# A change to a kernel

A Trainium2 kernel in Tile. Each change is traced through the code before it is run; then its result is given, and at the end why.

## The inputs

From the reference program:

~~~python
D_MODEL = 1024
BATCH = 1
SEQ = 512
DEPTH = 2
DEC_BATCH = 1
DEC_SEQ = 256
PAST_LEN = 128
N_MIXERS = 3
D_FF = 2816
NORM_EPS = 1e-6
HG_HEADS = 8
HG_KDIM = D_MODEL // HG_HEADS
HG_VDIM = D_MODEL // HG_HEADS
HG_CHUNK = 64
SW_HEADS = 16
SW_KV_HEADS = 4
SW_HEAD_DIM = D_MODEL // SW_HEADS
SW_WINDOW = 128
SW_BLOCK = 128
ROPE_THETA = 500000.0
ROPE_DIMS = SW_HEAD_DIM // 4
GRID_W = 64
NA_HEADS = 16
NA_HEAD_DIM = D_MODEL // NA_HEADS
NA_MAX_ROWS = 8
NA_COLS = 16
NA_QCOLS = 16
NA_KSPAN = NA_QCOLS + NA_COLS
N_LAYERS_A = len(range(0, DEPTH, N_MIXERS))
N_LAYERS_B = len(range(1, DEPTH, N_MIXERS))
N_LAYERS_C = len(range(2, DEPTH, N_MIXERS))
kernel_name = "hybrid_hgrn2_swa_natten_macaron_encoder"
F32 = jnp.float32
_drawn_inputs = setup_inputs
def setup_inputs(seed: int = 0) -> dict:
    key = jax.random.key(seed)
    ks = jax.random.split(key, 20)
    D = D_MODEL
    nrm = lambda k, shape, s: jax.random.normal(k, shape, F32) * s
    return {
        "x_prompt": nrm(ks[0], (BATCH, SEQ, D), 1.0),
        "x_sample": nrm(ks[1], (DEC_BATCH, DEC_SEQ, D), 1.0),
        "norm_g": 1.0 + nrm(ks[2], (DEPTH, 3, D), 0.02),
        "final_norm_g": 1.0 + nrm(ks[3], (D,), 0.02),
        "ffn_w1": nrm(ks[4], (DEPTH, 2, D, 2 * D_FF), D ** -0.5),
        "ffn_w2": nrm(ks[5], (DEPTH, 2, D_FF, D), D_FF ** -0.5),
        "hg_w_in": nrm(ks[6], (N_LAYERS_A, D, 5 * D), D ** -0.5),
        "hg_w_o": nrm(ks[7], (N_LAYERS_A, HG_HEADS * HG_VDIM, D), (HG_HEADS * HG_VDIM) ** -0.5),
        "hg_g_norm": 1.0 + nrm(ks[8], (N_LAYERS_A, HG_HEADS * HG_VDIM), 0.02),
        "hg_lb": nrm(ks[9], (2, DEPTH, HG_HEADS * HG_KDIM), 0.5),
        "sw_w_qkv": nrm(ks[10], (N_LAYERS_B, D, (SW_HEADS + 2 * SW_KV_HEADS) * SW_HEAD_DIM), D ** -0.5),
        "sw_w_o": nrm(ks[11], (N_LAYERS_B, SW_HEADS * SW_HEAD_DIM, D), (SW_HEADS * SW_HEAD_DIM) ** -0.5),
        "sw_sinks": nrm(ks[12], (N_LAYERS_B, SW_HEADS), 0.5),
        "na_w_qkv": nrm(ks[13], (N_LAYERS_C, D, 3 * NA_HEADS * NA_HEAD_DIM), D ** -0.5),
        "na_w_o": nrm(ks[14], (N_LAYERS_C, NA_HEADS * NA_HEAD_DIM, D), (NA_HEADS * NA_HEAD_DIM) ** -0.5),
        "na_rpb": nrm(ks[15], (N_LAYERS_C, NA_HEADS, 2 * NA_MAX_ROWS - 1, 2 * NA_COLS - 1), 0.1),
    }
def setup_inputs(seed=0):
    import zlib
    import numpy as np
    out = dict(_drawn_inputs(seed))
    spreads = {}
    factors = {'final_norm_g': 27.012,
     'hg_g_norm': 50.97,
     'sw_sinks': 200.0,
     'sw_w_qkv': 5.433,
     'sw_w_o': 5.441}
    for name, (base, spread) in spreads.items():
        noise = np.random.default_rng([zlib.crc32(name.encode()), seed]).standard_normal(out[name].shape)
        drawn = base * np.exp(spread * noise) if base else spread * noise
        out[name] = __import__('jax').numpy.asarray(drawn.astype(out[name].dtype))
    for name, factor in factors.items():
        out[name] = (out[name] * factor).astype(out[name].dtype)
    return out
~~~

## The kernel

This version passes the check below. Parts that the changes do not touch are left out, as marked.

~~~python
import itertools
import math
from contextlib import ExitStack, nullcontext
import concourse.bass as bass
import concourse.tile as tile
from concourse import mybir
from concourse._compat import with_exitstack
F32 = mybir.dt.float32
F32R = mybir.dt.float32r
U8 = mybir.dt.uint8
AF = mybir.ActivationFunctionType
ALU = mybir.AluOpType
AX = mybir.AxisListType
P = 128
D = 1024
DFF = 2816
NC = D // P
NF = DFF // P
TA, TB = 512, 256
T = TA + TB
NBLK = T // P
EPS = 1e-6
HEADS = 8
LEVELS = 7
KV = 4
# ... lines 26 to 29 left out
SEQS = ((0, TA), (TA, TB))
H = T // 2
HB = H // P
PLAIN = 2
GROUPS = (NF - PLAIN) // 4
WBUFS = 8
RAWBUFS = 4
SLOTS = 21
RING = 1024
# ... lines 39 to 45 stand in the diff
class Trunk:
    def __init__(self, ctx, tc, consts):
        self.tc, self.nc = tc, tc.nc
        pool = lambda name, **kw: ctx.enter_context(tc.tile_pool(name=name, bufs=1, **kw))
        self.cp = pool("consts")
        self.xp = pool("xp")
        self.wp = pool("wp")
        self.tp = pool("tp")
# ... lines 54 to 59 left out
        self.queue, self.loaded, self.staged, self.held = [], [], {}, 0
        self.setup(consts)
    def name(self, s):
        self.uid += 1
        return f"{s}_{self.uid}"
    def ps(self, n=512):
        t = self.pp.tile([P, 512], F32, tag="ps", name=self.name("ps"), bufs=8)
        return t[:, :n]
    def tmp(self, n, dt=F32):
        tag, bufs, size = ("tA", 8, TA) if n > TB else ("tB", 2, TB)
        t = self.tp.tile([P, size], dt, tag=tag, name=self.name(tag), bufs=bufs)
        return t[:, :n]
    def big(self, shape, dt=F32):
        return self.ap.tile(shape, dt, tag="big", name=self.name("big"), bufs=SLOTS)
    def stat(self, n, bufs=16):
        t = self.sp.tile([P, 8], F32, tag="stat", name=self.name("stat"), bufs=bufs)
        return t[:, :n]
    def xt(self):
        return self.xp.tile([P, D], F32, tag="x", name=self.name("x"), bufs=NBLK)
    def pairs(self, tiles):
        return [[(t[:, 0, lo : lo + n], t[:, 1, lo : lo + n]) for t in tiles] for lo, n in SEQS]
    def setup(self, consts):
# ... lines 82 to 88 left out
        raw = self.tmp(P)
        nc.scalar.dma_start(raw, ident)
        self.identr = cp.tile([P, P], F32R, name="ident_r")
        nc.vector.tensor_copy(self.identr, raw)
# ... lines 93 to 95 left out
        lo = 0
# ... lines 97 to 102 left out
        nc.vector.tensor_copy(self.cols, pt)
    def load_tables(self):
        nc, cp = self.nc, self.cp
        sinks = self.consts[5]
        self.nsinks = cp.tile([P, KV * GQ], F32, name="nsinks")
# ... lines 108 to 114 stand in the diff
        t = self.big([P, 8 * RD + 3 * P])
        self.rope = t[:, : 8 * RD].rearrange("p (b i d) -> p b i d", i=2, d=RD)
        self.nc.scalar.dma_start(self.rope, self.consts[2])
        self.band = t[:, 8 * RD :]
        self.nc.scalar.dma_start(self.band, self.consts[3])
    def plan(self, key, src, shape):
        self.queue.append((key, (src,), shape, None))
    def plan_quad(self, key, srcs, shape, order):
        self.queue.append((key, srcs, shape, order))
    def into(self, out, src):
# ... lines 125 to 132 stand in the diff
            t = self.wp.tile([P, 1024], F32, tag="wr", name=self.name("wr"), bufs=RAWBUFS)
            raw = t[:, : shape[0] * shape[1]].rearrange("p (a b) -> p a b", a=shape[0])
            if len(srcs) < 4:
                src = src.rearrange("(k p) c -> p k c", p=P)
            self.last_load = self.nc.sync.dma_start(raw, src)
            raws.append(raw)
        if len(raws) == 1:
            steps = self.plain_steps(key, raws[0], shape)
        else:
            steps = self.quad_steps(key, raws, srcs, how)
        self.loaded.append((len(raws), steps))
    def wtile(self):
        return self.wp.tile([P, 1024], F32R, tag="w", name=self.name("w"), bufs=WBUFS)
    def plain_steps(self, key, raw, shape):
        def go():
            n = shape[0] * shape[1]
            hi, lo = (self.wtile()[:, :n].rearrange("p (a b) -> p a b", a=shape[0]) for _ in range(2))
            self.nc.scalar.copy(hi, raw)
            self.nc.vector.tensor_sub(lo, raw, hi.bitcast(F32))
            self.staged[key] = (hi, lo, 2)
        return [(2, go)]
    def quad_steps(self, key, raws, srcs, order):
# ... lines 155 to 157 left out
        if up:
            a11, a12, a21, a22 = (flat(t[:, h : h + 4, :]) for t in raws for h in (0, 4))
            three = [srcs[1].rearrange("(k p) c -> p k c", p=P)[:, :4, :]]
        else:
            a11, a12, a21, a22 = (flat(t) for t in raws)
            three = [srcs[2][:, i : i + 1, :] for i in range(2)]
        s3 = []
        for i, src in enumerate(three):
            t = self.wp.tile([P, 512], F32, tag="s3", name=self.name("s3"), bufs=2)
            self.last_load = nc.sync.dma_start(t.rearrange("p (a b) -> p a b", a=src.shape[1]), src)
            self.into(t, a11[:, i * 512 : (i + 1) * 512])
            s3.append(t)
        self.into(a21, a22)
        def split(name, srcs, eng=None):
# ... lines 172 to 176 left out
            n = srcs[0].shape[-1]
            for i, src in enumerate(srcs):
                h, l = (t[:, i * n : (i + 1) * n] for t in (hi, lo))
                nc.scalar.copy(h, src)
# ... lines 181 to 183 left out
        own = {"p1": [a11], "p2": [a12], "p3": [a12], "p4": [a22], "p5": [a21], "p6": [a11], "p7": s3}
        pin = self.tc.keep_in_program_order
        add = {"second": lambda: nc.vector.tensor_add(a11, a11, a21), "fourth": lambda: nc.vector.tensor_add(a12, a12, a11)}
        before = {} if up else {"p6": "second", "p3": "fourth"}
        behind = {"p5": "second", "p4": "fourth"} if up else {}
        def step(name):
            if name in before:
                pin(add[before[name]]())
            split(name, own[name], nc.gpsimd if up and name == "p5" else None)
# ... lines 193 to 199 stand in the diff
            t = self.wp.tile([P, 1024], F32, tag="wr", name=self.name("wr"), bufs=RAWBUFS)
            nc.sync.dma_start(t.rearrange("p (a b) -> p a b", a=2), src[0])
            parts = [[t], [self.tmp(512), self.tmp(512)]]
            for a, t in enumerate(parts[1]):
                self.last_load = nc.sync.dma_start(t, src[1][:, a, :])
            return parts
        a11, a12, a21, a22 = (fetch(src) for src in srcs)
        more = self.big([P, 2, 512])
        s3 = [
            [self.wp.tile([P, 512], F32, tag="s3", name=self.name("s3"), bufs=2) for _ in range(2)],
            [more[:, a, :] for a in range(2)],
        ]
        for kp in range(2):
            for a, t in enumerate(s3[kp]):
                self.last_load = nc.sync.dma_start(t, srcs[2][kp][:, a, :])
                self.into(t, a11[0][0][:, a * 512 : (a + 1) * 512] if kp == 0 else a11[1][a])
# ... lines 216 to 226 stand in the diff
            for src in own[name][kp]:
                n = src.shape[-1]
                h, l = (t[:, at : at + n] for t in (hi, lo))
                self.split(src, h, l)
# ... lines 231 to 237 stand in the diff
        steps = self.loaded[0][1]
        n, go = steps.pop(0)
        go()
        self.held += n
        if not steps:
            self.loaded.pop(0)
        while self.queue and sum(e[0] for e in self.loaded) + len(self.queue[0][1]) <= RAWBUFS:
            self.load_next()
    def take(self, key):
        while key not in self.staged:
            self.stage_next()
        return self.staged[key][:2]
    def release(self, key):
        self.held -= self.staged.pop(key)[2]
    def done(self, key):
        self.release(key)
        self.ahead()
    def ahead(self):
        while self.queue or self.loaded:
            if not self.loaded:
                self.load_next()
            if self.held + self.loaded[0][1][0][0] > WBUFS:
# ... lines 260 to 263 left out
    def run_later(self, n=1):
        for _ in range(min(n, len(self.deferred))):
            self.deferred.pop(0)()
    def mm3(self, out, a, b, first, last):
        nc = self.nc
        nc.tensor.matmul(out, a[0], b[0], start=first, stop=False)
        nc.tensor.matmul(out, a[0], b[1], start=False, stop=False)
        nc.tensor.matmul(out, a[1], b[0], start=False, stop=last)
# ... lines 272 to 274 left out
    def load_x(self, srcs):
# ... lines 276 to 278 left out
        blocks = [srcs[s][lo : lo + P, :] for s, (_, n) in enumerate(SEQS) for lo in range(0, n, P)]
# ... lines 280 to 288 left out
        order = None
        for b in range(HB):
            with self.tc.issue_after(order) if order else nullcontext():
                order = self.norm_block(b, vector=b == 1) or order
# ... lines 293 to 298 left out
        def rest():
# ... lines 300 to 319 left out
    def turn(self, half, part, row, first=False):
# ... lines 321 to 329 left out
        for m in range(4 * part, 4 * part + 4):
# ... lines 331 to 343 left out
            if feeds_ffn:
                nc.scalar.activation(self.block(part, half, m % 4), pt, AF.Copy, scale=g)
                continue
            hi, lo = (self.h[m][:, i, half * H : (half + 1) * H] for i in range(2))
            nc.scalar.activation(hi, pt, AF.Copy, scale=g)
            nc.vector.scalar_tensor_tensor(lo, pt, g, hi.bitcast(F32), ALU.mult, ALU.subtract)
        if feeds_ffn and not first:
            for kp in range(2):
                self.put(f"b{part}{half}", kp, self.tn[(part, half)][:, kp])
    def block(self, part, half, k):
        if (part, half) not in self.tn:
            self.tn[(part, half)] = self.big([P, 2, 2, H])
        return self.tn[(part, half)][:, k // 2, k % 2, :]
    def put(self, name, kp, src):
        t = self.ops[(name, kp)] = self.big([P, 2, 2, H], F32R)
        self.split(src, t[:, :, 0, :], t[:, :, 1, :])
    def operand(self, name, k, ops=None):
        t = (ops or self.ops)[(name, k // 2)]
        return t[:, k % 2, 0, :], t[:, k % 2, 1, :]
    def mix(self, b11, b12, b21, b22, put):
# ... lines 364 to 366 left out
        put("t1", b12)
        sub(b11, b11, b22)
        sub(b21, b21, b11)
        put("t4", b21)
        put("t3", b22)
        put("t2", b11)
    def sums(self):
        for kp in range(2):
            tiles = (self.tn[(i // 2, i % 2)][:, kp] for i in range(4))
# ... lines 376 to 385 stand in the diff
            self.nc.sync.dma_start(t.bitcast(F32).rearrange("p a b c -> p (a b c)"), self.kept[(name, kp)])
    xn = [None] * NBLK
    def after_block(self, b, row):
        if row is None:
            self.final_block(b)
            return
        self.norm_block(b)
        if b % HB < HB - 1:
            return
        half = b // HB
        self.later(lambda: self.turn(half, 0, row), lambda: self.turn(half, 1, row))
        if half and row != 4:
            self.later(self.sums)
    def plan_ffn(self, tag, w1, w2):
        def up(i):
            gate, up = (w1[:, c * P : (c + 1) * P] for c in (i, NF + i))
            if i < PLAIN:
                self.plan((tag, i, 0), gate, (NC, P))
                self.plan((tag, i, 1), up, (NC, P))
            else:
                self.plan_quad((tag, i), (gate, up), (NC, P), UP)
        for g in range(GROUPS):
# ... lines 408 to 410 left out
            srcs = [rows[k][:, :, c * 512 : (c + 1) * 512] for c in range(2) for k in range(2)]
            self.plan_quad((tag, "down", g), srcs, (2, 512), DOWN)
# ... lines 413 to 416 left out
    def up_plain(self, tag, j, half):
        pss = []
        for c in range(2):
            wh, wl = self.take((tag, j, c))
# ... lines 421 to 433 left out
    def product(self, key, name, src, ps, first, last):
        wh, wl = self.take((*key, name))
# ... lines 436 to 449 left out
        key = (tag, j)
# ... lines 451 to 479 left out
    def down_quad(self, tag, g, hid):
        nc = self.nc
        cols = lambda b, c: self.x[b][:, c * 512 : (c + 1) * 512]
        if g == 0:
            for i in range(HB):
                x12, x21, x22 = cols(HB + i, 0), cols(i, 1), cols(HB + i, 1)
                nc.vector.tensor_add(x12, x12, x22)
                nc.vector.tensor_sub(x21, x21, x22)
        banks = {}
        for name in DOWN:
            wh, wl = self.take((tag, "down", g, name))
            chain = {"p2": "p1", "p4": "p5", "p3": "p7"}.get(name, name)
            for i in range(HB):
# ... lines 493 to 495 left out
                sl = slice(i * P, (i + 1) * P)
# ... lines 497 to 508 left out
                x22 = cols(HB + i, 1)
                dst = {"p2": cols(i, 0), "p4": cols(i, 1), "p3": cols(HB + i, 0)}.get(name, x22)
                self.add_x(dst, ps, -0.5 if name in ("p1", "p5") else 0.5)
            self.done((tag, "down", g, name))
        if g == GROUPS - 1:
            for i in range(HB):
                x12, x21, x22 = cols(HB + i, 0), cols(i, 1), cols(HB + i, 1)
                nc.vector.tensor_sub(x12, x12, x22)
                nc.vector.tensor_add(x21, x21, x22)
    def add_x(self, x, ps, c):
        if c == 1.0:
            self.nc.vector.tensor_add(x, ps, x)
        else:
            self.nc.vector.scalar_tensor_tensor(x, ps, c, x, ALU.mult, ALU.add)
    def ffn(self, tag, next_row):
# ... lines 524 to 561 left out
        banks = {}
        def add(b, k, hid):
            sl = slice(b * P, (b + 1) * P)
            for c in range(2):
                wh, wl = self.take((tag, "last", c))
# ... lines 567 to 585 left out
    def reload_x(self, blocks=range(NBLK)):
# ... lines 587 to 592 left out
    def proj_tok(self, tag, evac):
        rest = None
        for gb in range(NBLK):
            s, b = (0, gb) if gb < 4 else (1, gb - 4)
            ps = self.ps()
            sl = slice(gb * P, (gb + 1) * P)
            for k in range(NC):
                key = (tag, k // 2)
                wh, wl = self.take(key)
# ... lines 602 to 610 left out
                if k % 2:
                    if gb == NBLK - 1:
                        self.done(key)
                    if k < NC - 1:
                        yield
            if rest:
                rest()
            rest = evac(s, b, ps)
            if rest and gb == NBLK - 1:
                self.later(rest)
            yield
    @staticmethod
    def weave(main, feed, pieces, steps=LEVELS + 1):
        used = 0
        for i, _ in enumerate(main):
            while used * steps < (i + 1) * pieces:
                used += 1
                next(feed, None)
    @staticmethod
    def drain(it):
        for _ in it:
            pass
    def lower_bounds(self, row0):
        nc = self.nc
        a = self.cols[:, row0 : row0 + 32].rearrange("p (d l h) -> p d l h", d=2, l=2)
        buf = self.cp.tile([P, 6, 2, HEADS], F32, name="lb_buf")
# ... lines 637 to 641 left out
        nc.scalar.activation(buf[:, 1:3], buf[:, 1:3], AF.Exp)
        nc.vector.tensor_add(den, e0, e1)
        nc.vector.reciprocal(den, den)
        nc.vector.tensor_mul(e0, e0, den)
# ... lines 646 to 657 stand in the diff
                ps = banks[(chain, i)]
                sl = slice(i * P, (i + 1) * P)
                for k in range(4):
                    h, l = self.operand(FACTOR[name], k)
                    wh, wl = (t[:, k % 2, :] for t in ws[k // 2])
                    for q, (x, y) in enumerate(((h, wh), (h, wl), (l, wh))):
                        nc.tensor.matmul(
                            ps,
                            x[:, sl],
                            y,
                            start=name == chain and k == 0 and q == 0,
# ... lines 669 to 679 stand in the diff
        if c0 == 0:
            if "qk" not in hd:
                hd["qk"] = self.big([P, 2, T])
            dst, func = hd["qk"][:, 0, :], AF.Copy
        else:
            if "f" not in hd:
                hd["f"] = self.big([P, 2, T])
            dst, func = hd["f"][:, 4 - c0, :], AF.Sigmoid
        for half in halves:
            ps = self.ps(H)
            for kk in range(NC):
                b = self.operand(f"b{kk // 4}{half}", kk % 4)
                self.mm3(ps, (wh[:, kk, :], wl[:, kk, :]), b, kk == 0, kk == NC - 1)
                if kk in (2, 5):
                    yield
            self.nc.scalar.activation(dst[:, half * H : (half + 1) * H], ps, func)
            if half:
                self.done(key)
            yield
    def hgrn_gates(self, h, hd):
        nc = self.nc
        qs, kd, f = hd["qk"][:, 0, :], hd["qk"][:, 1, :], hd["f"]
        q, k = (self.big([P, 2, T]) for _ in range(2))
        for d in range(2):
            fd, j = f[:, 1 - d, :], slice(h, h + 1)
            nc.vector.tensor_scalar(fd, fd, self.om_lb[:, d, j], self.lb[:, d, j], ALU.mult, ALU.add)
            nc.scalar.activation(k[:, d, :], fd, AF.Identity, bias=1.0, scale=-1.0)
# ... lines 707 to 711 left out
    def scan_scores(self, pss, lhs, rhs):
        nc = self.nc
        for b in range(NBLK):
            s, i = (0, b) if b < 4 else (1, b - 4)
            nc.tensor.matmul(pss[s][:, i * P : (i + 1) * P], lhs(b), rhs(b), start=True, stop=True)
    def hgrn_scan(self, hd, v):
        nc = self.nc
        h, qs, kd, f, q, k = (hd[n] for n in ("h", "qs", "kd", "f", "q", "k"))
        ka = self.big([P, 2, T])
        kop, A = ka[:, 0, :], ka[:, 1, :]
        totals = self.big([P, 2, T])
        blk = lambda t, b: t[:, b * P : (b + 1) * P]
        def put(level, pss):
            for s, (off, n) in enumerate(SEQS):
                dst = A[:, off : off + n]
                if level == 0:
                    nc.vector.tensor_copy(dst, pss[s])
                    continue
                nb = n // P
                m = self.masks[:, level, :].unsqueeze(1).to_broadcast([P, nb, P])
                r = lambda t: t.rearrange("p (b j) -> p b j", b=nb)
                nc.vector.copy_predicated(r(dst), m, r(pss[s]))
        def picked(t, J):
            return bass.AP(t.tensor, t.offset, [list(t.ap[0]), [2 * J, T // (2 * J)], [T + J, 2], [1, J]])
        def packed(t, J):
            return t.rearrange("p (b g j) -> p b g j", g=2, j=J)
        tot, base = f, 0
        for l in range(LEVELS):
            c, J = T >> l, 1 << l
            nc.scalar.copy(packed(kop, J), picked(k, J))
            if J <= PACKED:
                qop = self.big([P, T])
                nc.scalar.copy(packed(qop, J), picked(q, J))
            def rhs(b):
                if J <= PACKED:
                    return blk(qop, b)
                return bass.AP(
                    q.tensor, q.offset + b * P, [list(q.ap[0]), [2 * J, P // (2 * J)], [T + J, 2], [1, J]]
                )
            pss = [self.ps(n) for _, n in SEQS]
            self.scan_scores(pss, lambda b: blk(kop, b), rhs)
            put(l, pss)
            if l == 0:
                pss = [self.ps(n) for _, n in SEQS]
                self.scan_scores(pss, lambda b: blk(kd, b), lambda b: blk(qs, b))
                put(LEVELS, pss)
            part = [list(q.ap[0])]
            both = bass.AP(q.tensor, q.offset, part + [[T + J, 2], [2 * J, c // 2], [1, J]])
            t = bass.AP(tot.tensor, tot.offset + base + 1, [list(tot.ap[0]), [T - 1, 2], [2, c // 2], [0, J]])
# ... lines 761 to 766 left out
            nc.vector.tensor_mul(
                totals[:, :, nbase : nbase + c // 2], tot[:, :, base : base + c : 2], tot[:, :, base + 1 : base + c : 2]
            )
            tot, base = totals, nbase
# ... lines 771 to 778 stand in the diff
                d, b = order[half * 4 + i]
                nc.tensor.transpose(pt[:, i * P : (i + 1) * P], blk(k[:, d, :], b), self.ident)
            nc.scalar.copy(kT[:, half * 4 : half * 4 + 4, :], pt.rearrange("p (a b) -> p a b", a=4))
        vb = lambda b: v[b][:, h * P : (h + 1) * P]
        pds = []
        for half in range(2):
            pd = self.ps()
            for i in range(4):
                d, b = order[half * 4 + i]
                nc.tensor.matmul(pd[:, i * P : (i + 1) * P], kT[:, half * 4 + i, :], vb(b), start=True, stop=True)
            pds.append(pd)
        state = {}
        for d, steps in ((0, ((0, None), (1, 0), (2, 1), (4, None))), (1, ((3, None), (2, 3), (1, 2), (5, None)))):
            for b, prev in steps:
                i = order.index((d, b))
                ds = pds[d][:, (i % 4) * P : (i % 4 + 1) * P]
                if prev is None:
                    nc.scalar.copy(S[:, i, :], ds)
                else:
                    dec = totals[:, 1 - d, base + b : base + b + 1]
                    nc.vector.scalar_tensor_tensor(S[:, i, :], S[:, order.index((d, prev)), :], dec, ds, ALU.mult, ALU.add)
                state[(d, b)] = S[:, i, :]
        yield
        pos = [self.ps(n) for _, n in SEQS]
        for b in range(NBLK):
            s, i = (0, b) if b < 4 else (1, b - 4)
            o = pos[s][:, i * P : (i + 1) * P]
            terms = [(blk(A, b), vb(b))]
            if (0, b - 1) in state and b != 4:
                terms.append((blk(q[:, F, :], b), state[(0, b - 1)]))
            if (1, b + 1) in state and b != 3:
# ... lines 810 to 824 stand in the diff
            lo = c * D + h * P
# ... lines 826 to 841 stand in the diff
            for two in range(2):
                half, c = (two, one) if by_cols else (one, two)
                for i in range(2):
                    lo = half * 512 + i * 256
                    self.plan((tag, half, c, i), w_o[lo : lo + 256, c * 512 : (c + 1) * 512], (2, 512))
    def plan_swa(self, w_qkv, w_o):
        for tag, c in (("kv", D), ("q0", 0), ("q1", 512)):
            self.plan_tok(tag, w_qkv, c)
        self.plan_out("sw_o", w_o)
    def hgrn(self, lb_row, gn_row, next_row):
# ... lines 852 to 855 left out
        self.hss = self.cp.tile([P, HEADS, NBLK], F32, name="hss")
        heads = [{} for _ in range(HEADS)]
        for half in range(2):
            for n, (h, c) in enumerate(LEAD):
                for i, _ in enumerate(self.hgrn_chunk(h, heads[h], c, (half,))):
                    if half == 0 and n and i != 1:
                        self.run_later()
            self.run_later(len(self.deferred))
        vs = {}
        def vtile(b):
            if b not in vs:
                vs[b] = self.xt()
            return vs[b]
        cols = lambda b, c: vtile(b)[:, c * 512 : (c + 1) * 512]
        def evac_v(name, i, ps):
            x11, x12, x21, x22 = cols(i, 0), cols(HB + i, 0), cols(i, 1), cols(HB + i, 1)
            if name == "p1":
                nc.scalar.activation(x22, ps, AF.Copy, scale=-1.0)
            elif name == "p2":
                nc.scalar.copy(x11, ps)
            elif name == "p4":
                nc.vector.tensor_add(x21, ps, x22)
            elif name == "p3":
                nc.vector.tensor_sub(x12, ps, x22)
            elif name == "p5":
                nc.vector.tensor_sub(x22, x22, ps)
# ... lines 882 to 889 stand in the diff
        def stream():
            for h in range(1, HEADS):
                for c in (0, 3, 4):
# ... lines 893 to 910 stand in the diff
            if name == "p1":
                if i == 0:
                    gq["x22"] = wide()
                nc.scalar.activation(gq["x22"][:, i], ps, AF.Copy, scale=-1.0)
                return
            if name == "p2":
                if i == 0:
                    gq["x11"] = wide()
# ... lines 919 to 957 stand in the diff
                if half == 0:
                    uT[h] = self.big([P, 2, T], F32R)
                pt = self.ps(H)
                for i in range(HB):
                    src = vs[half * HB + i][:, h * P : (h + 1) * P]
                    nc.tensor.transpose(pt[:, i * P : (i + 1) * P], src, self.ident)
                gn = self.cols[:, gn_row + h : gn_row + h + 1]
# ... lines 965 to 989 stand in the diff
    def rotate(self, ps, heads, pos, t):
        nc = self.nc
        v = lambda t: t.rearrange("p (h d) -> p h d", d=HD)
        x, tv = v(ps), v(t)
        nc.scalar.copy(tv[:, :, RD:], x[:, :, RD:])
        c, sn = (self.rope[:, pos, i, :].unsqueeze(1) for i in range(2))
        h2 = RD // 2
        nc.vector.tensor_mul(tv[:, :, :RD], x[:, :, :RD], c.to_broadcast([P, heads, RD]))
        rv = self.tmp(heads * RD).rearrange("p (h d) -> p h d", d=RD)
        nc.vector.tensor_mul(rv[:, :, :h2], x[:, :, h2:RD], sn[:, :, :h2].to_broadcast([P, heads, h2]))
        nc.vector.tensor_mul(rv[:, :, h2:], x[:, :, :h2], sn[:, :, h2:].to_broadcast([P, heads, h2]))
        nc.vector.tensor_add(tv[:, :, :RD], tv[:, :, :RD], rv)
    def transpose_r(self, dst, src):
        self.nc.tensor.transpose(dst.bitcast(F32R), src, self.identr)
    def swa(self, next_row):
# ... lines 1005 to 1007 left out
        kT = [self.big([P, 2, T], F32R) for _ in range(KV)]
        vv = [self.big([P, 3, KV, P], F32R) for _ in range(2)]
        def put_kv(s, b, ps):
            off, n = SEQS[s]
            gb = off // P + b
            st = self.big([P, KV, 2, P], F32R)
# ... lines 1014 to 1017 left out
            nc.scalar.copy(kh[:, :, HD:], kh[:, :, :HD].bitcast(F32))
            nc.scalar.copy(kl[:, :, HD:], kl[:, :, :HD].bitcast(F32))
# ... lines 1020 to 1023 left out
            def rest():
# ... lines 1025 to 1030 left out
        self.drain(self.proj_tok("kv", put_kv))
# ... lines 1032 to 1067 left out
        wo = self.out_proj("sw_o", 0, tiles, None)
        for _ in range(8):
# ... lines 1070 to 1075 left out
        extra.append((65, lambda: split_out((1,))))
        extra += [(66 + i * 3 / 2, piece(wo)) for i in range(24)]
        extra.append((84, lambda: split_out((2,))))
        self.pipeline(list(units(range(KV))), extra)
        split_out((3,))
        self.drain(wo)
        self.drain(self.out_proj("sw_o", 1, tiles, next_row))
    def out_proj(self, tag, half, act, next_row):
        for c in range(2):
            for b in range(NBLK):
                ps = self.ps()
                sl = slice(b * P, (b + 1) * P)
                for i in range(4):
                    key = (tag, half, c, i // 2)
                    wh, wl = self.take(key)
                    t = act[half * 4 + i]
                    self.mm3(ps, (t[:, 0, sl], t[:, 1, sl]), (wh[:, i % 2, :], wl[:, i % 2, :]), i == 0, i == 3)
                    if i == 1:
                        if b == NBLK - 1:
                            self.done(key)
                        yield
                self.add_x(self.x[b][:, c * 512 : (c + 1) * 512], ps, 1.0)
                if b == NBLK - 1:
                    self.done(key)
                if half and c:
                    self.after_block(b, next_row)
                    if b >= 4:
                        self.run_later()
                elif not half and b % 2:
                    self.run_later()
# ... lines 1106 to 1130 stand in the diff
        y, r = self.big([P, D]), self.stat(1)
        nc.scalar.activation(y, self.x[b], AF.Square, accum_out=r)
        nc.scalar.activation(r, r, AF.Sqrt, bias=self.eps, scale=1.0 / D)
        nc.vector.reciprocal(r, r)
        s, row = (0, b * P) if b * P < TA else (1, b * P - TA)
        width = 512 if b == NBLK - 1 else D
        for lo in range(0, D, width):
            sl = slice(lo, lo + width)
            nc.vector.scalar_tensor_tensor(y[:, sl], self.x[b][:, sl], r, self.g_final[:, sl], ALU.mult, ALU.mult)
            nc.sync.dma_start(outs[s][row : row + P, sl], y[:, sl])
    def load_final(self):
        self.g_final = self.big([P, D])
        with self.tc.issue_after(self.last_load.ins):
            self.nc.sync.dma_start(self.g_final, self.out_args[0].partition_broadcast(P))
    def pipeline(self, units, extra):
        events = []
        def at(step, rank, *calls):
            events.append((step, rank, len(events), calls))
        for i, u in enumerate(units):
            t = 4 * i
            at(t - (3 if i else 5), 5, u.query)
            at(t - 2, 3.5, u.turn)
            for h in range(GQ):
                at(t + h // 2, 0, lambda u=u, h=h: u.scores(h))
            at(t + 2, 2, u.sink)
            for h in range(GQ):
                at(t + 1 + h // 2, 2, lambda u=u, h=h: u.exps(h))
            at(t + 2, 2, u.denominator)
            for j in range(u.nkb):
                at(t + 7 + j, 1, lambda u=u, j=j: u.probs(j))
                at(t + 9 + j, 4, lambda u=u, j=j: u.values(j))
            at(t + 8 + u.nkb, 4, u.finish)
        for step, call in extra:
            at(step, 3, call)
        for _, _, _, calls in sorted(events, key=lambda e: e[:3]):
            for c in calls:
                c()
class Unit:
    def __init__(self, k, s, b, g, q, kT, vv, of):
        self.k, self.s, self.b, self.g, self.q = k, s, b, g, q
        self.kT, self.vv, self.of = kT[g], vv, of
        self.off, n = SEQS[s]
        nb = n // P
# ... lines 1174 to 1197 left out
        ps = k.ps(self.nk)
# ... lines 1199 to 1234 left out
        hi, lo = k.tmp(512, F32R), k.tmp(512, F32R)
# ... lines 1236 to 1243 left out
        hi, lo = self.split[j]
        nc.tensor.matmul(self.po, v, hi, start=(j == 0), stop=False)
        nc.tensor.matmul(self.po, v, lo, start=False, stop=(j == self.nkb - 1))
# ... lines 1247 to 1251 left out
        lo = self.off + self.b * P
# ... lines 1253 to 1301 left out
def _shape_constants():
# ... lines 1303 to 1306 left out
    masks = np.zeros((P, LEVELS + 1, P), np.float32)
# ... lines 1308 to 1310 left out
    half = RD // 2
# ... lines 1312 to 1338 left out
def kernel(**inputs):
# ... lines 1340 to 1348 left out
    for name, a in given.items():
        arrays[f"in_{name}_dram"] = a
        args.append(nc.dram_tensor(f"in_{name}_dram", a.shape, _mybir.dt.from_np(a.dtype), kind="ExternalInput").ap())
    for i, (shape, dtype) in enumerate(_OUTS):
        dt = _mybir.dt.from_np(_np.dtype(dtype))
        args.append(nc.dram_tensor(f"out_{i}_dram", shape, dt, kind="ExternalOutput").ap())
# ... lines 1355 to 1359 left out
~~~

## The check

Each version is built for the chip and then run in the instruction-level simulator with its race detector on. The run must end, and the outputs must be finite and agree with the reference within bounds. A version can fail by a data race, a semaphore race, a deadlock, NaN or inf, wrong values, a read of memory that it has not written, or a refusal by the build. The simulator fills memory that was never written with NaN and refuses most reads of bytes that still belong to an earlier tile. Tile gives a tile its slot at its first write; tiles of one tag take their slots in the order in which the code first writes them, while other ready work may be reordered; a deadlock over slots is found when the kernel is built.

## Change 1, to the kernel above

~~~diff
--- before.py
+++ after.py
@@ -39,7 +39,6 @@
 PACKED = 1
 UP = ("p1", "p7", "p2", "p5", "p4", "p6", "p3")
 TOK = ("p1", "p2", "p7", "p6", "p5", "p4", "p3")
-GATE = ("p1", "p2", "p3", "p7", "p6", "p4", "p5")
 LEAD = ((0, 0), (0, 3), (0, 4), (1, 0))
 DOWN = ("p1", "p2", "p5", "p4", "p7", "p6", "p3")
 FACTOR = {"p1": "b00", "p2": "b10", "p3": "b11", "p4": "t4", "p5": "t1", "p6": "t2", "p7": "t3"}
@@ -108,7 +107,8 @@
         nc.scalar.dma_start(self.nsinks, sinks.partition_broadcast(P))
         nc.gpsimd.tensor_scalar(self.nsinks, self.nsinks, -1.0, 1.0, ALU.mult, ALU.mult)
     def load_masks(self):
-        raw, self.masks = self.big([P, LEVELS + 1, P]), self.big([P, LEVELS + 1, P], U8)
+        raw = self.big([P, LEVELS + 1, P])
+        self.masks = self.tp.tile([P, LEVELS + 1, P], U8, tag="tB", name=self.name("masks"), bufs=2)
         self.nc.scalar.dma_start(raw, self.consts[1])
         self.nc.gpsimd.tensor_copy(self.masks, raw)
     def load_bands(self):
@@ -125,8 +125,8 @@
         self.nc.gpsimd.dma_start(out, src, accum_op=ALU.add)
     def load_next(self):
         key, srcs, shape, how = self.queue.pop(0)
-        if how in (TOK, GATE):
-            self.loaded.append((len(srcs), self.tok_steps(key, srcs, how)))
+        if how == TOK:
+            self.loaded.append((len(srcs), self.tok_steps(key, srcs)))
             return
         raws = []
         for src in srcs:
@@ -193,7 +193,7 @@
             if name in behind:
                 pin(add[behind[name]]())
         return [(1 if up else 2, lambda name=name: step(name)) for name in order]
-    def tok_steps(self, key, srcs, order):
+    def tok_steps(self, key, srcs):
         nc = self.nc
         flat = lambda t: t.rearrange("p a b -> p (a b)")
         def fetch(src):
@@ -216,11 +216,10 @@
             for t, u in zip(a21[kp], a22[kp]):
                 self.into(t, u)
         own = {"p1": a11, "p2": a12, "p3": a12, "p4": a22, "p5": a21, "p6": a11, "p7": s3}
-        second, fourth = (a11, a21), (a12, a11)
-        sums = {"p6": (second,), "p3": (fourth,)} if order == TOK else {"p3": (second, fourth)}
+        sums = {"p6": (a11, a21), "p3": (a12, a11)}
         def step(name, kp):
-            for out, more in sums.get(name, ()):
-                for t, u in zip(out[kp], more[kp]):
+            if name in sums:
+                for t, u in zip(sums[name][0][kp], sums[name][1][kp]):
                     self.tc.keep_in_program_order(nc.vector.tensor_add(t, t, u))
             hi, lo = self.wtile(), self.wtile()
             at = 0
@@ -231,7 +230,7 @@
                 at += n
             view = lambda t: t.rearrange("p (a b) -> p a b", a=2)
             self.staged[(*key, name, kp)] = (view(hi), view(lo), 2)
-        return [(2, lambda name=name, kp=kp: step(name, kp)) for name in order for kp in range(2)]
+        return [(2, lambda name=name, kp=kp: step(name, kp)) for name in TOK for kp in range(2)]
     def stage_next(self):
         if not self.loaded:
             self.load_next()
@@ -376,10 +375,10 @@
             self.mix(*tiles, lambda name, src: self.put(name, kp, src))
     def spill_factors(self):
         self.kept = {}
-        for name in ("t3", "t2", "t4", "t1"):
+        for name in ("t3", "t2", "t1", "t4"):
             for kp in range(2):
                 t = self.kept[(name, kp)] = self.dp.tile([P, 4 * H], F32, name=self.name("kept"))
-                self.nc.sync.dma_start(t, self.ops[(name, kp)].bitcast(F32).rearrange("p a b c -> p (a b c)"))
+                self.nc.gpsimd.dma_start(t, self.ops[(name, kp)].bitcast(F32).rearrange("p a b c -> p (a b c)"))
     def reload_factor(self, name):
         for kp in range(2):
             t = self.ops[(name, kp)] = self.big([P, 2, 2, H], F32R)
@@ -646,12 +645,12 @@
         nc.vector.tensor_sub(lb, e0, e0)
         nc.vector.tensor_scalar(om, lb, -1.0, 1.0, ALU.mult, ALU.add)
         self.lb, self.om_lb = lb, om
-    def tok_quad(self, key, order, chains, evac):
-        nc = self.nc
-        banks = {}
-        for name in order:
+    def tok_quad(self, key, evac):
+        nc = self.nc
+        banks, used = {}, []
+        for name in TOK:
             ws = [self.take((*key, name, kp)) for kp in range(2)]
-            chain = chains.get(name, name)
+            chain = {"p2": "p1", "p4": "p5", "p3": "p7"}.get(name, name)
             for i in range(HB):
                 if name == chain:
                     banks[(chain, i)] = self.ps()
@@ -669,11 +668,18 @@
                             stop=k == 3 and q == 2,
                             skip_group_check=True,
                         )
+                    if k == 1:
+                        if used and i:
+                            self.done(used.pop(0))
+                        yield name, i, 0
                 evac(name, i, ps)
                 if i == HB - 1:
-                    for kp in range(2):
-                        self.done((*key, name, kp))
-                yield name, i
+                    used += [(*key, name, kp) for kp in range(2)]
+                if i == HB - 1 or (used and not i):
+                    self.done(used.pop(0))
+                yield name, i, 1
+        for k in used:
+            self.done(k)
     def hgrn_chunk(self, h, hd, c0, halves):
         key = ("hgrn", h, c0)
         wh, wl = self.take(key)
@@ -771,8 +777,9 @@
             yield
         F, Bk = 1, 0
         order = ((0, 0), (0, 1), (0, 2), (0, 4), (1, 1), (1, 2), (1, 3), (1, 5))
-        kT = self.big([P, 8, P])
-        S = self.big([P, 8, P])
+        kT = self.big([P, 12, P])
+        S = self.big([P, 12, P])
+        squares = kT[:, 8:, :], S[:, 8:10, :]
         for half in range(2):
             pt = self.ps()
             for i in range(4):
@@ -810,15 +817,14 @@
                 terms.append((blk(q[:, Bk, :], b), state[(1, b + 1)]))
             for j, (l_, r_) in enumerate(terms):
                 nc.tensor.matmul(o, l_, r_, start=(j == 0), stop=(j == len(terms) - 1))
-        squares = self.big([P, T])
         for s, (off, n) in enumerate(SEQS):
             nb = n // P
-            sq = squares[:, off : off + n]
-            nc.scalar.square(sq, pos[s])
+            sq = squares[s]
+            nc.scalar.square(sq, pos[s].rearrange("p (b j) -> p b j", b=nb))
             for b in range(nb):
                 nc.scalar.copy(vb(off // P + b), pos[s][:, b * P : (b + 1) * P])
             nc.vector.tensor_reduce(
-                self.hss[:, h, off // P : off // P + nb], sq.rearrange("p (b j) -> p b j", b=nb), AX.X, ALU.add
+                self.hss[:, h, off // P : off // P + nb], sq, AX.X, ALU.add
             )
     def plan_hgrn(self, w_in, w_o):
         def chunk(h, c):
@@ -826,16 +832,16 @@
             self.plan(("hgrn", h, c), w_in[:, lo : lo + P], (NC, P))
         for h, c in LEAD:
             chunk(h, c)
-        def quad(key, lo, order):
+        def quad(key, lo):
             rows = w_in[:, lo : lo + D].rearrange("(k m a p) c -> k m p a c", k=2, m=2, p=P)
             srcs = [[rows[k][m][:, :, c * 512 : (c + 1) * 512] for m in range(2)] for c in range(2) for k in range(2)]
-            self.plan_quad(key, srcs, None, order)
-        quad(("v",), D, TOK)
+            self.plan_quad(key, srcs, None, TOK)
+        quad(("v",), D)
         for h in range(1, HEADS):
             for c in (0, 3, 4):
                 if (h, c) not in LEAD:
                     chunk(h, c)
-        quad(("g",), 2 * D, GATE)
+        quad(("g",), 2 * D)
         self.plan_out("hg_o", w_o, True)
     def plan_out(self, tag, w_o, by_cols=False):
         for one in range(2):
@@ -882,8 +888,8 @@
             else:
                 nc.vector.tensor_add(x22, ps, x22)
         self.spill_factors()
-        for name, i in self.tok_quad(("v",), TOK, {"p2": "p1", "p4": "p5", "p3": "p7"}, evac_v):
-            if (name, i) == ("p6", HB - 1):
+        for at in self.tok_quad(("v",), evac_v):
+            if at == ("p6", HB - 1, 1):
                 self.load_masks()
                 self.hgrn_gates(0, heads[0])
         scan = lambda hd: self.hgrn_scan(hd, vs)
@@ -893,18 +899,11 @@
                     if (h, c) not in LEAD:
                         yield from self.hgrn_chunk(h, heads[h], c, range(2))
                 self.hgrn_gates(h, heads[h])
-        feed = stream()
-        lead = 4
-        for h in range(HEADS - 1):
-            pieces = 18 - (2 if h == 0 else 0) - (lead if h == HEADS - 2 else 0)
-            self.weave(scan(heads[h]), feed, pieces)
-        self.drain(feed)
         rs = self.cp.tile([P, HEADS, NBLK], F32, name="hrs")
         def rstds(part):
             r = rs[:, part * 4 : part * 4 + 4, :]
             nc.scalar.activation(r, self.hss[:, part * 4 : part * 4 + 4, :], AF.Sqrt, bias=self.eps, scale=1.0 / P)
             nc.vector.reciprocal(r, r)
-        rstds(0)
         wide = lambda: self.big([P, HB, 512])
         gq = {}
         def evac_g(name, i, ps):
@@ -919,39 +918,35 @@
                 nc.scalar.activation(gq["x11"][:, i], ps, AF.Silu)
                 return
             x22 = gq["x22"][:, i]
-            if name == "p3":
+            if name == "p5":
+                nc.vector.tensor_sub(x22, x22, ps)
                 if i == 0:
-                    gq["x12"] = wide()
-                nc.vector.tensor_sub(gq["x12"][:, i], ps, x22)
-                return
-            x12 = gq["x12"][:, i]
-            if name == "p4":
+                    gq["s22"] = wide()
+                nc.scalar.activation(gq["s22"][:, i], x22, AF.Silu)
+                gated(1, 1, i)
+            elif name in ("p4", "p3"):
+                q = "x21" if name == "p4" else "x12"
                 if i == 0:
-                    gq["x21"] = wide()
-                x21 = gq["x21"][:, i]
-                nc.vector.tensor_add(x21, ps, x22)
-                nc.scalar.activation(x21, x21, AF.Silu)
-                gated(0, 1, i)
-            elif name == "p5":
-                nc.vector.tensor_sub(x22, x22, ps)
-                nc.scalar.activation(x22, x22, AF.Silu)
-                gated(1, 1, i)
-                nc.vector.tensor_add(x12, ps, x12)
-                nc.scalar.activation(x12, x12, AF.Silu)
-                gated(1, 0, i)
+                    gq[q] = wide()
+                t = gq[q][:, i]
+                if name == "p4":
+                    nc.vector.tensor_add(t, ps, x22)
+                else:
+                    nc.vector.tensor_sub(t, ps, x22)
+                nc.scalar.activation(t, t, AF.Silu)
+                gated(int(name == "p3"), int(name == "p4"), i)
             else:
                 nc.vector.tensor_add(x22, ps, x22)
-                if name == "p6":
-                    nc.vector.tensor_sub(x12, x12, ps)
         def gated(half, part, i):
             b = half * HB + i
-            sg = gq[f"x{part + 1}{half + 1}"][:, i]
-            for j in range(4):
-                h = part * 4 + j
-                u = vs[b][:, h * P : (h + 1) * P]
-                nc.vector.scalar_tensor_tensor(
-                    u, u, rs[:, h, b : b + 1], sg[:, j * P : (j + 1) * P], ALU.mult, ALU.mult
-                )
+            sg = gq["s22" if half and part else f"x{part + 1}{half + 1}"][:, i]
+            u = vs[b][:, part * 512 : (part + 1) * 512]
+            nc.vector.tensor_mul(u, u, sg)
+        def scaled(part, blocks):
+            for b in blocks:
+                for h in range(4 * part, 4 * part + 4):
+                    u = vs[b][:, h * P : (h + 1) * P]
+                    nc.scalar.activation(u, u, AF.Copy, scale=rs[:, h, b : b + 1])
         uT = [None] * HEADS
         def turned(half, part):
             for h in range(4 * part, 4 * part + 4):
@@ -965,25 +960,37 @@
                 hi, lo = (uT[h][:, i, half * H : (half + 1) * H] for i in range(2))
                 nc.scalar.activation(hi, pt, AF.Copy, scale=gn)
                 nc.vector.scalar_tensor_tensor(lo, pt, gn, hi.bitcast(F32), ALU.mult, ALU.subtract)
-        gate = self.tok_quad(("g",), GATE, {"p2": "p1"}, evac_g)
-        next(gate)
-        self.reload_factor("t3")
-        self.weave(scan(heads[-1]), gate, 3 * HB - 1)
-        for name in ("t2", "t4", "t1"):
-            self.reload_factor(name)
+        def gate():
+            need = {"p1": "t3", "p2": "t2", "p7": "t1", "p6": "t4"}
+            for at in self.tok_quad(("g",), evac_g):
+                if at[1:] == (HB - 1, 1) and at[0] in need:
+                    self.reload_factor(need[at[0]])
+                yield at
+        feed = itertools.chain(stream(), gate())
+        for h in range(HEADS - 1):
+            self.weave(scan(heads[h]), feed, 16 if h == 0 else 18)
+        rstds(0)
+        scaled(0, range(NBLK))
+        self.weave(scan(heads[-1]), feed, 20)
         rstds(1)
-        for name, i in gate:
-            if name == "p7":
-                gated(0, 0, i)
-            elif (name, i) == ("p6", 1):
+        rest = [*range(HB, NBLK), *range(HB)]
+        for i in range(HB):
+            gated(0, 0, i)
+        for at in feed:
+            if rest:
+                scaled(1, rest[:1])
+                del rest[0]
+            if at == ("p5", 1, 0):
                 turned(0, 0)
-            elif (name, i) == ("p5", 1):
+            elif at == ("p3", 1, 0):
                 turned(0, 1)
                 self.reload_x(range(HB))
         wo = self.out_cols("hg_o", uT, next_row)
-        for _ in range(4):
+        for _ in range(2):
             next(wo)
         turned(1, 1)
+        for _ in range(2):
+            next(wo)
         turned(1, 0)
         self.reload_x(range(HB, NBLK))
         self.drain(wo)
@@ -1106,25 +1113,28 @@
                 yield
     def out_cols(self, tag, act, next_row):
         for c in range(2):
-            for b in range(NBLK):
-                ps = self.ps()
-                sl = slice(b * P, (b + 1) * P)
-                for h in range(HEADS):
-                    key = (tag, h // 4, c, h % 4 // 2)
-                    wh, wl = self.take(key)
-                    t = act[h]
-                    w = wh[:, h % 2, :], wl[:, h % 2, :]
-                    self.mm3(ps, (t[:, 0, sl], t[:, 1, sl]), w, h == 0, h == HEADS - 1)
-                    if h % 2 and b == NBLK - 1:
-                        self.done(key)
-                    if h == 3:
+            for group in ((0,), (1,), (2,), (3, 4, 5)):
+                banks = {}
+                for half in range(2):
+                    for b in group:
+                        if not half:
+                            banks[b] = self.ps()
+                        sl = slice(b * P, (b + 1) * P)
+                        for i in range(4):
+                            key = (tag, half, c, i // 2)
+                            wh, wl = self.take(key)
+                            t = act[half * 4 + i]
+                            w = wh[:, i % 2, :], wl[:, i % 2, :]
+                            self.mm3(banks[b], (t[:, 0, sl], t[:, 1, sl]), w, half + i == 0, half * i == 3)
+                            if i % 2 and b == NBLK - 1:
+                                self.done(key)
+                        if half:
+                            self.add_x(self.x[b][:, c * 512 : (c + 1) * 512], banks[b], 1.0)
+                            if c:
+                                self.after_block(b, next_row)
+                                if b >= 4:
+                                    self.run_later()
                         yield
-                self.add_x(self.x[b][:, c * 512 : (c + 1) * 512], ps, 1.0)
-                if c:
-                    self.after_block(b, next_row)
-                    if b >= 4:
-                        self.run_later()
-                yield
     def final_block(self, b):
         nc = self.nc
         outs = self.out_args[1]
~~~

### Trace

1. Hunks in order.
   - GATE is dropped, so the g projection also uses TOK.
   - `load_masks`: the mask moves from tag "big" to tag "tB" (2 slots).
   - `load_next`/`tok_steps`: the order argument goes.
   - `spill_factors`: order t3, t2, t1, t4, issued from gpsimd instead of sync.
   - `tok_quad`: fixed chains, two yields per block, staggered `done`.
   - `hgrn_scan`: kT and S grow to [P,12,P], and the squares live in their tails.
   - `plan_hgrn`: TOK for both quads.
   - `hgrn`: the gate stream is chained behind the chunk stream, with new `evac_g`, `gated`, `scaled` and an s22 tile.
   - The tail of `hgrn`: new positions for `turned`, `reload_x` and `next(wo)`.
   - `out_cols`: groups of blocks, two weight halves, PSUM banks in `banks`.

2. Mask tile. [P,8,P] U8 is 1024 bytes per partition, and a tB slot is 256 × 4 = 1024 bytes, so the tag does not grow. The mask holds one of two slots from v's p6 until the last scan's `copy_predicated`. Does any printed code in that interval need two tB tiles? `rotate` runs in swa, after the last scan; `setup` ran earlier; `tok_steps` uses `tmp(512)`, which is tA. None is printed. The end of `hgrn_gates` (within 707 to 711) is left out and gives no ground for a finding. The mask writer is still `self.nc.gpsimd.tensor_copy(self.masks, raw)`, SBUF to SBUF, before the first scan.

3. Spill. The names and tiles are the same, and `reload_factor` looks the tile up by name. The source is viewed as F32 and the destination is F32, so there is no cast; the Trainium skill's DMA page permits a plain copy from GpSimd. It also warns that a queue does not order a DMA against an earlier one whose bytes it reads. The reload on sync reads a DRAM pool tile that the spill wrote, and Tile tracks that tile and emits the wait.

4. `tok_quad`, HB = 3. In p1, i=0 and i=1 release nothing, as `used` is empty. At i=2 both keys enter `used` and kp 0 is done, after its last matmul. In p2, i=0 releases p1's kp 1 by `used and not i`. At i=1, k=1, `used` is empty. The pattern repeats, and p3's last key goes in the final loop once the generator is exhausted. Tiles that must be held when p2 is taken: 2 left over plus 4 is 6, against WBUFS = 8. Each key is released once, after its use.

5. g through TOK. `sums` adds a11 += a21 at p6, then a12 += a11 at p3, per kp. p1 has taken a11 before p6, p2 has taken a12 before p3, and p5 and p4 read a21 and a22, which no sum alters. This is the v sequence. Factors needed: p7 t3, p6 t2, p5 t1, p4 t4. The reloads come at the ends of p1, p2, p7, p6 in that same order, each before the consumer resumes. Every factor is present under its name.

6. `evac_g` algebra. p1 gives x22 = -p1; p2's chain gives x11 = p1+p2; p7 and p6 fall to the else branch: x22 = p7+p6-p1. p5 subtracts, and s22 = silu(x22) is a separate tile, so raw x22 survives. p4's bank holds p5+p4, so x21 = p4+p6+p7-p1. p3's bank holds p7+p3, so x12 = p3+p1+p5-p6. `evac_v` has the same signs and order. The gates are x11 for (0,0), x21 for (0,1), x12 for (1,0), s22 for (1,1), matching `cols(HB + i, 0)` as x12. Writing silu over x22 would have broken p4 and p3; the separate tile closes that.

7. Counting the stream. A chunk yields 6. Head 1 has 12 left because (1,0) is in LEAD, and heads 2 to 7 have 18 each: 120 in all. Scans 0 to 6 take 16 + 6·18 = 124, so four gate pieces fall in scan 6: p1 i=0 and i=1. Scan 7 takes 20 more, reaching 24 = p1, p2, p7, p6 complete with t4 reloaded. So p5, the first caller of `gated`, starts only after scan 7 and `rstds(1)`. Nothing scales or gates a v column that a scan still needs: `scaled(0, ...)` touches heads 0 to 3 after scan 6, while scan 7 reads only head 7.

8. Scale before or after gate? Per-row scale and gate commute. `rest` is 3,4,5,0,1,2, one per piece, so all six are scaled during p5's six pieces. `turned(0, 0)` at ("p5",1,0) follows the `gated(0,0,i)` loop and `scaled(0)`. `turned(0, 1)` at ("p3",1,0) follows all of p4 and the scaling. The half-1 turns follow the whole stream. Each input is complete.

9. Slots of "big": 21 of 6144 bytes ([P,2,T]); [P,12,P] is also 1536 × 4 = 6144. Late scan 6, b01 being finished with the chunks: 6 b tiles; q6, k6, ka, totals; qk7, f7, q7, k7; `more`; x22; kT, S: 6+4+4+1+1+2 = 18. This takes qk6 and f6 as finished after level 0, by the printed `tot, base = totals, nbase`; lines 761 to 766 are left out. It fits. Scan 7 is lighter: b01 is finished with the chunks, b00 dies at p1, b10 at p2, and each reloaded pair replaces a dead one, about 15. At v's p6: 8 b, 4 t, 3 head tiles, raw, q, k: 18. At `turned(0, 0)`: b11, t1, t4 (6), x22, s22, four uT: 12. No cycle over slots follows.

10. PSUM, 8 banks. In scan 7 p7 holds 3, p6 one, the scan two between its yields. In p4: p7's 3 plus p5's 3. `turned(0,0)` in p5 adds one to 5. It fits.

11. Squares. kT[:, 8:, :] is [P,4,128] for 512 columns and S[:, 8:10, :] is [P,2,128] for 256. The PSUM source is rearranged to the same shape. Transposes and states use only indices 0 to 7, and the reduce reads just the bytes the square wrote. Rows 10 and 11 of S are never read.

12. `out_cols`. start holds at half=0, i=0; `half * i == 3` holds only at half=1, i=3. Each block has its own bank. Four `next(wo)` cover blocks 0 and 1 in both weight halves, reading uT's half 0 and x[0], x[1], reloaded in p3. Block 2 is also in half 0; 3 to 5 come after `turned(1, 0)` and the second reload. Plan order with `by_cols` is c, then half, then i; four weights are 8 tiles, and `done` at b=5 follows the last use. The x slots freed by vs[0..2] have their last reads in `turned(0, 1)`, before `reload_x(range(HB))`.

13. Operands. `scaled` is a ScalarE Copy with a [P,1] scale on SBUF, and `gated` a VectorE multiply of [P,512] fp32 tiles; both legal. `itertools` is imported, and all closures are defined before `feed` runs.

14. No fault was found. The riskiest access is the x22 tile allocated in scan 6, with most of the 21 "big" slots live; `squares = kT[:, 8:, :], S[:, 8:10, :]` removes an extra tile. The residual doubt is the left-out users of tB and big. The forecast is a pass.

Verdict before the run: it passes the check (chance of passing: 82 in 100).

### Result

The version passed the check. It also gave the right result on a Trainium2 chip.

## Why change 1 passed

A near version read memory that it had not written, or went out of bounds:

~~~text
RuntimeError: Attempt to read data for sbuf tensor hrs_5457 (id: 588) accessed memory that's uninitialized
~~~

From that version to this one:

~~~diff
--- before.py
+++ after.py
@@ -732,5 +732,5 @@
                 dst = A[:, off : off + n]
                 if level == 0:
-                    nc.scalar.copy(dst, pss[s])
+                    nc.vector.tensor_copy(dst, pss[s])
                     continue
                 nb = n // P
@@ -941,10 +941,11 @@
             b = half * HB + i
             sg = gq["s22" if half and part else f"x{part + 1}{half + 1}"][:, i]
-            for j in range(4):
-                h = part * 4 + j
-                u = vs[b][:, h * P : (h + 1) * P]
-                nc.vector.scalar_tensor_tensor(
-                    u, u, rs[:, h, b : b + 1], sg[:, j * P : (j + 1) * P], ALU.mult, ALU.mult
-                )
+            u = vs[b][:, part * 512 : (part + 1) * 512]
+            nc.vector.tensor_mul(u, u, sg)
+        def scaled(part, blocks):
+            for b in blocks:
+                for h in range(4 * part, 4 * part + 4):
+                    u = vs[b][:, h * P : (h + 1) * P]
+                    nc.scalar.activation(u, u, AF.Copy, scale=rs[:, h, b : b + 1])
         uT = [None] * HEADS
         def turned(half, part):
@@ -970,10 +971,15 @@
             self.weave(scan(heads[h]), feed, 16 if h == 0 else 18)
         rstds(0)
-        self.weave(scan(heads[-1]), feed, 22)
+        scaled(0, range(NBLK))
+        self.weave(scan(heads[-1]), feed, 20)
         rstds(1)
+        rest = [*range(HB, NBLK), *range(HB)]
+        for i in range(HB):
+            gated(0, 0, i)
         for at in feed:
-            if at[0] == "p6" and at[2]:
-                gated(0, 0, at[1])
-            elif at == ("p5", 1, 0):
+            if rest:
+                scaled(1, rest[:1])
+                del rest[0]
+            if at == ("p5", 1, 0):
                 turned(0, 0)
             elif at == ("p3", 1, 0):
~~~

The tightest point is how many gate pieces run inside the last scan. The chunk stream yields 120 pieces: 12 for head 1 and 18 for each of heads 2 to 7. Scans 0 to 6 take 16 + 6·18 = 124, so four gate pieces are already used. `self.weave(scan(heads[-1]), feed, 20)` brings that to 24, which is p1, p2, p7 and p6 at six each. p5 first runs in `for at in feed`, after `rstds(1)`.

The near version wove 22, reaching piece 26. That piece resumes after ("p5", 0, 0) and runs `evac_g`, whose `gated(1, 1, 0)` multiplied by `rs[:, h, b : b + 1]` for heads 4 to 7. `rstds(1)` had not yet written them. The message names only `hrs`; the counts and the differing lines fix the read and the write that it lacked.

This version also takes `rs` out of `gated`. Outside `rstds`, only `scaled` reads it: `scaled(0, range(NBLK))` after `rstds(0)`, `scaled(1, rest[:1])` after `rstds(1)`. The 20 still matters: an early `gated(1, 1, 0)` would overwrite head 7's columns of `vs` around the scan that needs them raw (not run). The deciding rule, that bytes must be written before they are read, comes from the message and the stated check.

The trace in hindsight. Step 7 decided it: its counts 120, 124 and 24 recount correctly and place p5 after `rstds(1)`. It has one false phrase, "p5, the first caller of `gated`": the loop `gated(0, 0, i)` calls it earlier, also after `rstds(1)`, so its conclusion stands. Step 14 ranks slot pressure as the riskiest access; the near version failed over the `hrs` order that step 7 had closed. Step 2 rested partly on left-out lines 707 to 711, and step 9 on 761 to 766. The pass settles, for this build, the doubts about tB and big slots.

To carry over. When generator work is woven into another loop, count the pieces consumed at each boundary, and check that the first piece that reads a statistic, or overwrites an operand of that loop, comes after the statistic is written and the operand last read.
